# A change to a kernel

A Trainium2 kernel in raw Bass. Each change is traced through the code before it is run; then its result is given, and at the end why.

## The inputs

From the reference program:

~~~python
D_MODEL = 1024
BATCH = 1
SEQ = 512
DEPTH = 1
DEC_BATCH = 8
DEC_SEQ = 1
PAST_LEN = 2048
PAGE_SIZE = 128
HEAD_DIM = 64
MIX_WIDTH = D_MODEL
SGU_GROUPS = (MIX_WIDTH // 2) // HEAD_DIM
ATT_HEADS = (MIX_WIDTH // 2) // HEAD_DIM
SGU_WIDTH = SGU_GROUPS * HEAD_DIM
ATT_WIDTH = ATT_HEADS * HEAD_DIM
PROJ_COLS = 2 * SGU_WIDTH + 3 * ATT_WIDTH
CHUNK = 128
BLOCK = 128
DILATED_PATTERNS = ((128, 1), (512, 4), (2048, 16))
MAX_WINDOW = 2048
ROPE_THETA = 10000.0
N_EXPERT_GROUPS = 4
EXPERTS_PER_GROUP = 8
N_EXPERTS = N_EXPERT_GROUPS * EXPERTS_PER_GROUP
EXPERT_TOP_K = 2
D_EXPERT = 128
EPS = 1e-6
kernel_name = "hybrid_sgu_dilated_attn_hmoe_step"
_drawn_inputs = setup_inputs
def setup_inputs(seed: int = 0) -> dict:
    key = jax.random.key(seed)
    ks = jax.random.split(key, 20)
    f32 = jnp.float32
    nrm = lambda k, shape, scale: jax.random.normal(k, shape, f32) * scale
    buf = min(MAX_WINDOW, PAST_LEN)
    return {
        "x_prompt": nrm(ks[0], (BATCH, SEQ, D_MODEL), 1.0),
        "x_sample": nrm(ks[1], (DEC_BATCH, DEC_SEQ, D_MODEL), 1.0),
        "cache_win_k": nrm(ks[2], (DEPTH, DEC_BATCH, buf, ATT_HEADS, HEAD_DIM), 1.0),
        "cache_win_v": nrm(ks[3], (DEPTH, DEC_BATCH, buf, ATT_HEADS, HEAD_DIM), 1.0),
        "ln1_g": 1.0 + nrm(ks[4], (DEPTH, D_MODEL), 0.02),
        "w_in": nrm(ks[5], (DEPTH, D_MODEL, PROJ_COLS), D_MODEL ** -0.5),
        "sgu_norm_g": 1.0 + nrm(ks[6], (DEPTH, SGU_GROUPS, HEAD_DIM), 0.02),
        "sgu_w": nrm(ks[7], (DEPTH, SGU_GROUPS, CHUNK, CHUNK), CHUNK ** -0.5),
        "sgu_b": 1.0 + nrm(ks[8], (DEPTH, SGU_GROUPS, CHUNK), 0.02),
        "w_out": nrm(ks[9], (DEPTH, MIX_WIDTH, D_MODEL), MIX_WIDTH ** -0.5),
        "ln2_g": 1.0 + nrm(ks[10], (DEPTH, D_MODEL), 0.02),
        "w_router_group": nrm(ks[11], (DEPTH, D_MODEL, N_EXPERT_GROUPS), D_MODEL ** -0.5),
        "b_router_group": nrm(ks[12], (DEPTH, N_EXPERT_GROUPS), 0.01),
        "w_router_expert": nrm(ks[13], (DEPTH, D_MODEL, N_EXPERTS), D_MODEL ** -0.5),
        "b_router_expert": nrm(ks[14], (DEPTH, N_EXPERTS), 0.01),
        "w_gate": nrm(ks[15], (DEPTH, N_EXPERTS, D_MODEL, D_EXPERT), D_MODEL ** -0.5),
        "w_up": nrm(ks[16], (DEPTH, N_EXPERTS, D_MODEL, D_EXPERT), D_MODEL ** -0.5),
        "w_down": nrm(ks[17], (DEPTH, N_EXPERTS, D_EXPERT, D_MODEL), D_EXPERT ** -0.5),
        "lnf_g": 1.0 + nrm(ks[18], (D_MODEL,), 0.02),
    }
def setup_inputs(seed=0):
    import zlib
    import numpy as np
    out = dict(_drawn_inputs(seed))
    spreads = {}
    factors = {'sgu_norm_g': 2.786, 'ln2_g': 2.704, 'b_router_expert': 5.683, 'lnf_g': 2.908}
    for name, (base, spread) in spreads.items():
        noise = np.random.default_rng([zlib.crc32(name.encode()), seed]).standard_normal(out[name].shape)
        drawn = base * np.exp(spread * noise) if base else spread * noise
        out[name] = __import__('jax').numpy.asarray(drawn.astype(out[name].dtype))
    for name, factor in factors.items():
        out[name] = (out[name] * factor).astype(out[name].dtype)
    return out
~~~

## The kernel

This version passes the check below. Parts that the changes do not touch are left out, as marked.

~~~python
from contextlib import ExitStack
import numpy as np
import concourse.bass as bass
from concourse import mybir
F32 = mybir.dt.float32
I32 = mybir.dt.int32
F16 = mybir.dt.float16
ALU = mybir.AluOpType
ACT = mybir.ActivationFunctionType
AX = mybir.AxisListType.X
P = 128
D = 1024
KD = D // P
SEQ = 512
NS = 8
NT = SEQ // P + 1
HEADS, HD = 8, 64
W = HEADS * HD
PAST = 2048
DILATIONS = (1, 4, 16)
NPAT = len(DILATIONS)
NG, EPG = 4, 8
NE = NG * EPG
# ... lines 24 to 27 left out
TOTAL = ROUNDS * PAIRS
ROWS = SEQ + NS
# ... lines 30 to 32 left out
H_UP, W_UP = 16.0, 64.0
UNDO = 1.0 / (H_UP * W_UP)
P_UP, V_UP = 4096.0, 64.0
UNDO_PV = 1.0 / (P_UP * V_UP)
PIECES = 4
# ... lines 38 to 40 left out
C_ROPE = C_MASK + 4 * P
C_LTRI = C_ROPE + 2 * NT * HD
C_IOTA = C_LTRI + P
C_M100 = C_IOTA + TOTAL
C_ECODE = C_M100 + EPG
C_VAL = C_ECODE + NE
C_HM = C_VAL + 4 * NT
# ... lines 48 to 54 stand in the diff
    c = np.zeros((P, C_END), np.float32)
    r = np.arange(P)
# ... lines 57 to 65 left out
    for t in range(NT):
        pos = (t * P + r if t < NT - 1 else np.full(P, PAST)).astype(np.float32)
        ang = (pos[:, None] * inv[None, :]).astype(np.float32).astype(np.float64)
        at = C_ROPE + t * HD
# ... lines 70 to 76 left out
    for k in range(2):
        for t in range(NT):
            at = C_VAL + 2 * (k * NT + t)
# ... lines 80 to 82 left out
    for part in range(2):
        c[part * NS * HEADS + bh, C_HM + bh % HEADS] = 1
# ... lines 85 to 100 stand in the diff
    scalar = UNITS[n][0] in BY_SCALAR
# ... lines 102 to 109 stand in the diff
SPLIT = ("h", "att", "sgu")
def turned_out(n):
    split = TURNS[n][0] in SPLIT
    return split, sum((u[0] in SPLIT) == split for u in TURNS[:n + 1])
# ... lines 114 to 131 stand in the diff
    for _kind, _b, _part in fill_of(_n):
# ... lines 133 to 140 stand in the diff
    h2_dram = nc.dram_tensor("h2_rows", (ROWS, D), F32, kind="Internal").ap()
    q_dram = nc.dram_tensor("sample_q", (NS, W), F32, kind="Internal").ap()
    y2_dram = nc.dram_tensor("expert_rows", (2 * ROWS, D), F32, kind="Internal").ap()
    with ExitStack() as ctx:
        def sb(name, shape, dt=F32):
            return ctx.enter_context(nc.sbuf_tensor(name, shape, dt))
# ... lines 147 to 153 stand in the diff
        h2T = sb("h2T", [P, KD, P])
        gain = sb("gain", [P, D])
        gv = sb("gv", [P, 512])
        big = sb("big", [P, 4 * 6144])
        ident = sb("ident", [P, P])
# ... lines 159 to 165 stand in the diff
        negm = sb("negm", [P, 32])
        den = sb("den", [P, 32])
        stat = sb("stat", [P, 72])
        epsc = sb("epsc", [P, 1])
        flag = sb("flag", [P, 1], I32)
        def cut(base, at, *shape):
            n = int(np.prod(shape))
            v = base[:, at:at + n]
            if len(shape) == 2:
                return v.rearrange("p (a b) -> p a b", a=shape[0])
            if len(shape) == 3:
                return v.rearrange("p (a b c) -> p a b c", a=shape[0], b=shape[1])
            return v
# ... lines 179 to 181 left out
        val = small[:, o:o + 4 * NT].rearrange("p (a v) -> p a v", v=2)
        o += 4 * NT
# ... lines 184 to 190 stand in the diff
        qn = cut(big, 4608, 2, W)
        qs = cut(big, 5632, W)
# ... lines 193 to 204 left out
        vv = cut(big, 18432, NT, W)
# ... lines 206 to 212 left out
        hT = hflat[:, :].bitcast(F16).rearrange("p (a k n) -> p a k n", a=2, k=KD)
        wg = wflat[:, :].bitcast(F16).rearrange("p (s a k n) -> p s a k n", s=2, a=2, k=KD)
# ... lines 215 to 227 left out
        s_sb = cut(att, 0, 2, 512)
        p_sb = cut(att, 1024, 2, 512)
# ... lines 230 to 235 stand in the diff
        gvb = gv[:, 0:W]
        sall = gv[0:NS * HEADS, 0:NPAT * P + 1]
        at = [0]
# ... lines 239 to 271 left out
        banks = [ctx.enter_context(nc.psum_tensor(f"bank{i}", [P, 512], F32)) for i in range(8)]
        acc, tp, sbk, ptb, ovb = banks[0:2], banks[2:4], banks[4:6], banks[6], banks[7]
        x_in = [sem(f"x_in{t}") for t in range(NT)]
        gain_in = sem("gain_in")
        ident_in, rope_in, mask_in, consts_in, gv_in, wt_in, wt_mask = [
# ... lines 277 to 281 left out
        squares, h_ready = sem("squares"), sem("h_ready")
        tp_ready, tp_free_a, tp_free_d = sem("tp_ready"), sem("tp_free_scalar"), sem("tp_free_vector")
        turn_high, w_high, w_split, fin_high = sem("turn_high"), sem("w_high"), sem("w_split"), sem("fin_high")
        va_sum, va_root = sem("va_sum"), sem("va_root")
        acc_ready, free_d, free_a = sem("acc_ready"), sem("acc_free_vector"), sem("acc_free_scalar")
# ... lines 287 to 289 left out
        ones_set, eps_set, rooted = sem("ones_set"), sem("eps_set"), sem("rooted")
        prods, sums = sem("prods"), sem("sums")
        self_s, st_ready, sall_ready, sexp, sp_ready, stb_ready, ptm_zeroed, ptm_ready, sample_pv, heads_masked, fin_ready, fin_copied, v_high, v_split = [
            sem(n) for n in ("self_s", "st_ready", "sall_ready", "sexp", "sp_ready", "stb_ready", "ptm_zeroed", "ptm_ready",
                             "sample_pv", "heads_masked", "fin_ready", "fin_copied", "v_high", "v_split")]
        va_ready, sgu_s_ready = sem("va_ready"), sem("sgu_s_ready")
        sq2, h2_ready, r_done = sem("sq2"), sem("h2_ready"), sem("router_done")
        h2w = [sem(f"h2_written{t}") for t in range(NT)]
# ... lines 298 to 321 left out
        def free_wait(eng, n):
            if n >= 2:
                scalar, count = evacuated(n - 2)
                eng.wait_ge(free_a if scalar else free_d, count)
        def left(eng, unit):
            scalar, count = evacuated(UNIT[unit])
            eng.wait_ge(free_a if scalar else free_d, count)
        def wait_turned_out(eng, unit):
            split, count = turned_out(TURN[unit])
            eng.wait_ge(tp_free_d if split else tp_free_a, count)
# ... lines 332 to 338 left out
        def _(sp):
# ... lines 340 to 424 left out
            sp.wait_ge(h2w[0], 16)
            gate_up_loads(sp, 1, 2)
            down_load(sp, 1, 2)
            sp.wait_ge(h2w[1], 16)
            gate_up_loads(sp, 2, 4)
            down_load(sp, 2, 4)
            sp.wait_ge(out_v, 32)
# ... lines 432 to 438 stand in the diff
                used = n - 4 if n < 9 else n - 3
                before = (n - 2) % 4
                if n > 5:
                    sp.wait_ge(gu_in[1][before], weights(n - 1, before))
# ... lines 443 to 460 left out
            for t in LAST_ORDER:
                n = rows_of(t)
                for k in range(2):
                    at = k * ROWS + t * P
                    sp.dma_start(rows[0:n, t, k], y2_dram[at:at + n, :]).then_inc(rows_in[t], 16)
            for i, t in enumerate(LAST_ORDER):
                sp.wait_ge(y_ready, i + 1)
                sp.dma_start(yp[t] if t < NT - 1 else ys, x[0:rows_of(t), t, :]).then_inc(y_out, 16)
# ... lines 469 to 474 stand in the diff
            vp = v_prompt.rearrange("a b (t p) h d -> (a b p) t (h d)", p=P)
# ... lines 476 to 492 left out
            pool.dma_start(sgu_v_sample.rearrange("a b t h d -> (a b t) (h d)"), vn[0:NS, 4, :]).then_inc(out_s, 16)
# ... lines 494 to 503 stand in the diff
                pool.wait_ge(h2w[t], 16)
# ... lines 505 to 546 left out
        def _(act):
            act.dma_start(gain[:, :], ln1_g.partition_broadcast(P)).then_inc(gain_in, 16)
            act.dma_start(ident[:, :], const[:, C_IDENT:C_IDENT + P]).then_inc(ident_in, 16)
            def turn(unit, dst):
# ... lines 551 to 553 left out
                src = tp[TURN_BANK[n]][:, 0:4 * m].rearrange("p (c m) -> p c m", c=4)
                nc.scalar.activation(dst, src, ACT.Copy).then_inc(tp_free_a, 1)
            def turn_split(unit, dst):
                n = TURN[unit]
                m = dst.shape[-1]
                act.wait_ge(tp_ready, n + 1)
                src = tp[TURN_BANK[n]][:, 0:4 * m].rearrange("p (c m) -> p c m", c=4)
                nc.scalar.activation(dst, src, ACT.Copy, scale=H_UP).then_inc(turn_high, 1)
# ... lines 562 to 576 stand in the diff
                    act.wait_ge(tp_ready, 2 * (t - 1))
                n = rows_of(t)
                nc.scalar.activation(hbuf[0:n, t % 2, :], x[0:n, t, :], ACT.Square, scale=D ** -0.5,
                                     accum_out=stat[0:n, t:t + 1]).then_inc(squares, 1)
# ... lines 581 to 587 stand in the diff
            split_high(0, 0)
# ... lines 589 to 596 left out
            turn_h(4)
# ... lines 598 to 609 stand in the diff
                n, rows = UNIT[("va", t)], rows_of(t)
                act.wait_ge(acc_ready, n + 1)
                if t >= 1:
                    act.wait_ge(va_sum, t)
                z = acc[n % 2][0:rows, 0:W]
                nc.scalar.activation(vn[0:rows, t], z, ACT.Copy, scale=UNDO)
                nc.scalar.activation(sqt[0:rows], z, ACT.Square, scale=UNDO * HD ** -0.5).then_inc(free_a, 1)
# ... lines 617 to 626 stand in the diff
                if n >= 2:
# ... lines 628 to 630 left out
            def copy_pt(n):
# ... lines 632 to 635 left out
                nc.scalar.activation(pt_sb[:, n % 2, 0:width], ptb[:, 0:width], ACT.Copy).then_inc(pt_copied, 1)
            def high_v(b):
# ... lines 638 to 641 left out
                    act.wait_ge(sample_pv, b)
# ... lines 643 to 698 stand in the diff
            nc.scalar.activation(ex, ex, ACT.Exp).then_inc(eexp, 1)
            def high_e(n, slot, q):
# ... lines 701 to 703 left out
                nc.scalar.activation(esplit[q][:, 0], places[slot][:, q // 2, q % 2, :].rearrange("p (k f) -> p k f", k=KD),
                                     ACT.Copy, scale=W_UP).then_inc(e_high, 1)
# ... lines 706 to 767 left out
        def _(dve):
            steps = {dv: 0, dv_more: 0}
            def step(ins, chain=dv):
                steps[chain] += 1
# ... lines 772 to 789 stand in the diff
                                       in1=wg[:, n % 2, 0, 2 * i:2 * i + 2, :],
                                       op0=ALU.mult, op1=ALU.subtract).then_inc(w_split, 1)
            dve.wait_ge(gain_in, 16)
            def norm(t):
                n = rows_of(t)
                dve.wait_ge(rooted, t + 1)
# ... lines 796 to 798 left out
            def rope(kind, t):
                u = UNIT[(kind, t)]
                n = rows_of(t)
                dst = kn[0:n, t] if kind == "k" else (qn[0:n, t % 2] if t < NT - 1 else qs[0:n])
                z = acc[u % 2][0:n, 0:W].rearrange("p (h n) -> p h n", h=HEADS)
                d3 = dst.rearrange("p (h n) -> p h n", h=HEADS)
                t3 = rtmp[0:n].rearrange("p (h n) -> p h n", h=HEADS)
                half = HD // 2
                def tb(table, a, b):
                    return table[0:n, t, a:b].unsqueeze(1).to_broadcast([n, HEADS, b - a])
                dve.wait_ge(acc_ready, u + 1)
                if kind == "q" and 2 <= t < NT - 1:
                    dve.wait_ge(tp_ready, TURN[("q", t - 2)] + 1)
                V.tensor_tensor(d3, z, tb(cos, 0, HD), ALU.mult)
                V.tensor_tensor(t3[:, :, 0:half], z[:, :, half:HD], tb(sin, 0, half), ALU.mult)
                V.tensor_tensor(t3[:, :, half:HD], z[:, :, 0:half], tb(sin, half, HD), ALU.mult).then_inc(free_d, 1)
                dve.wait_ge(free_d, evacuated(u)[1])
                V.tensor_tensor(dst, dst, rtmp[0:n], ALU.add).then_inc(q_ready if kind == "q" else k_ready, 1)
                dve.wait_ge(q_ready if kind == "q" else k_ready, t + 1)
# ... lines 818 to 837 left out
            rope("q", 2)
# ... lines 839 to 847 stand in the diff
                    sum_prod(t - 2)
            pr = rtmp[0:NS]
            step(V.tensor_tensor(pr, qs[0:NS], kn[0:NS, 4], ALU.mult))
            V.tensor_reduce(stat[0:NS, 32:40], pr.rearrange("p (h n) -> p h n", h=HEADS), AX, ALU.add).then_inc(self_s, 1)
# ... lines 852 to 867 left out
            def va(t):
                n = rows_of(t)
                dst = vn[0:n, t]
                g3 = dst.rearrange("p (h n) -> p h n", h=HEADS)
                r8, y8 = stat[0:n, 48:56], stat[0:n, 56:64]
                left(dve, ("va", t))
                V.tensor_reduce(r8, sqt[0:n].rearrange("p (h n) -> p h n", h=HEADS), AX, ALU.add).then_inc(va_sum, 1)
                dve.wait_ge(va_root, t + 1)
                step(V.reciprocal(y8, r8))
                step(V.tensor_tensor(g3, g3, y8.unsqueeze(2).to_broadcast([n, HEADS, HD]), ALU.mult))
                V.tensor_tensor(dst, dst, gvb[0:n], ALU.mult).then_inc(va_ready, 1)
# ... lines 879 to 893 left out
            R = NS * HEADS
# ... lines 895 to 909 left out
            def sample_columns():
                dve.wait_ge(stb_ready, 1)
                dve.wait_ge(ptm_zeroed, 1)
                src = tp[1][:, 0:NPAT * R].rearrange("p (a r) -> p a r", a=NPAT)
# ... lines 914 to 921 left out
            def mix(j):
                u = UNIT[("mix", j)]
                dve.wait_ge(acc_ready, u + 1)
                for g in range(2):
                    cols_ = slice((2 * j + g) * HD, (2 * j + g + 1) * HD)
                    src = acc[u % 2][:, g * 256:(g + 1) * 256].rearrange("p (t n) -> p t n", t=4)
                    last = V.scalar_tensor_tensor(out=uu[:, 0:4, cols_], in0=src,
                                                  scalar=bcol[:, 2 * j + g:2 * j + g + 1], in1=uu[:, 0:4, cols_],
# ... lines 930 to 937 stand in the diff
                if n + 2 < len(TASKS):
# ... lines 939 to 947 left out
                for b in VALUE_AFTER.get(n, []):
# ... lines 949 to 956 stand in the diff
                    dve.wait_ge(consts_in, 128)
# ... lines 958 to 967 left out
            dve.wait_ge(sample_pv, NS)
# ... lines 969 to 976 stand in the diff
                split_low(6, i)
            def add_out(t, half):
                n, u = rows_of(t), UNIT[("out", 2 * t + half)]
                dve.wait_ge(acc_ready, u + 1)
                xh = x[0:n, t, half * 512:(half + 1) * 512]
                V.scalar_tensor_tensor(out=xh, in0=acc[u % 2][0:n, :], scalar=UNDO, in1=xh,
# ... lines 983 to 1000 stand in the diff
            def over_t(v, m):
# ... lines 1002 to 1088 left out
            def low_x(n, b):
                dve.wait_ge(x_high, n + 1)
                for c in range(2):
                    last = V.scalar_tensor_tensor(out=xsplit[:, b, 4 * c:4 * c + 4, 1, :],
# ... lines 1093 to 1149 left out
        def _(pe):
            T = nc.tensor
            def turns(unit, parts):
                n = TURN[unit]
                bank = TURN_BANK[n]
                if bank in TURN_BANK[:n]:
                    before = n - 1 - TURN_BANK[:n][::-1].index(bank)
                    wait_turned_out(pe, TURNS[before])
                m = parts[0].shape[0]
                for c, src in enumerate(parts):
                    ins = T.transpose(tp[bank][:, c * m:(c + 1) * m], src, ident[0:m, 0:m])
                ins.then_inc(tp_ready, 1)
            def quarter(rows, base=0):
                return [rows[:, base + c * P:base + (c + 1) * P] for c in range(4)]
# ... lines 1164 to 1168 left out
            def project(unit):
                kind, t = unit
                wait_turned_out(pe, ("h", 2 * t + 1))
                free_wait(pe, UNIT[unit])
                for k in range(KD):
                    if k % 2 == 0:
                        pe.wait_ge(w_split, PIECES * W_ORDER.index(kind) + k // 2 + 1)
                    part_of(unit, k)
            def three_passes(out, tokens, k, place, columns):
                for high_low, part in ((0, 0), (0, 1), (1, 0)):
# ... lines 1179 to 1184 stand in the diff
                ins = three_passes(acc[u % 2][0:n, 0:W], slice(t * P, t * P + n), k, W_ORDER.index(kind) % 2, slice(0, W))
                if k == KD - 1:
                    ins.then_inc(acc_ready, 1)
            def turn_qk(kind, t):
                pe.wait_ge(q_ready if kind == "q" else k_ready, t + 1)
# ... lines 1190 to 1206 stand in the diff
                    wait_turned_out(pe, ("k", NT - 2))
# ... lines 1208 to 1219 left out
            def pv(n):
# ... lines 1221 to 1230 left out
            R = NS * HEADS
# ... lines 1232 to 1238 left out
            def turn_probs():
# ... lines 1240 to 1242 left out
                T.matmul(tp[1][0:NS, NPAT * R:(NPAT + 1) * R], bind, diag, start=True, stop=True).then_inc(stb_ready, 1)
            def sample_values(b, p_):
                if p_ == 0:
# ... lines 1246 to 1257 stand in the diff
                    ins.then_inc(sample_pv, 1)
            def mix(j):
                u = UNIT[("mix", j)]
                free_wait(pe, u)
# ... lines 1262 to 1267 left out
                ins.then_inc(acc_ready, 1)
            def fill(kind, t, part):
                if kind == "pv":
                    sample_values(t, part)
                    return
# ... lines 1273 to 1278 stand in the diff
                part_of((kind, t), part)
            def turn_head(kind, t):
                if kind == "att":
                    pe.wait_ge(o_done, HEADS * (t + 1))
                else:
                    left(pe, ("mix", 3))
# ... lines 1285 to 1293 stand in the diff
                    scores(n + 2)
# ... lines 1295 to 1302 stand in the diff
                    turn_probs()
            def router(t):
                n = rows_of(t)
                wait_turned_out(pe, ("h2", 2 * t + 1))
                for k in range(KD):
                    ins = T.matmul(ptb[0:n, t * 36:(t + 1) * 36], h2T[:, k, 0:n], wr[:, k, :],
# ... lines 1309 to 1327 stand in the diff
            project_out(0, 0)
# ... lines 1329 to 1335 left out
            project_out(1, 0)
# ... lines 1337 to 1352 stand in the diff
                ins = T.matmul(acc[0][:, (t + 1) * NE:NT * NE], ones[:, :],
                               M[:, t:t + 1, :].to_broadcast([P, later, NE]), start=False, stop=t == NT - 2)
            ins.then_inc(ranks, 1)
            def table_sums(part, a, b):
                m = b - a
                pe.wait_ge(onehots, part + 1)
# ... lines 1359 to 1362 left out
                ins.then_inc(tabs, 1)
# ... lines 1364 to 1370 stand in the diff
                for k in range(KD):
# ... lines 1372 to 1394 left out
            def work(first, last):
# ... lines 1396 to 1406 left out
                rest = (last - start - 1) % 4 + 1
# ... lines 1408 to 1434 left out
def kernel(**inputs):
# ... lines 1436 to 1458 left out
    for name, v in feeds.items():
        v = np.ascontiguousarray(v)
        arrays["in_" + name] = v
        args.append(nc.dram_tensor("in_" + name, v.shape, mybir.dt.from_np(v.dtype), kind="ExternalInput").ap())
    for name, shape in outs:
        args.append(nc.dram_tensor("out_" + name, shape, F32, kind="ExternalOutput").ap())
# ... lines 1465 to 1467 left out
~~~

## The check

Each version is built for the chip and then run in the instruction-level simulator with its race detector on. The run must end, and the outputs must be finite and agree with the reference within bounds. A version can fail by a data race, a semaphore race, a deadlock, NaN or inf, wrong values, a read of memory that it has not written, or a refusal by the build. The simulator fills memory that was never written with NaN and refuses most reads of bytes that still belong to an earlier tile.

## Change 1, to the kernel above

~~~diff
--- before.py
+++ after.py
@@ -48,7 +48,8 @@
 C_BIND = C_HM + HEADS
 C_BINDT = C_BIND + NS
 C_VALID = C_BINDT + NS * HEADS
-C_END = C_VALID + 1
+C_SUM = C_VALID + 1
+C_END = C_SUM + NS
 def rows_of(t):
     return P if t < NT - 1 else NS
 def constants():
@@ -85,16 +86,17 @@
         c[part * NS * HEADS + bh, C_BIND + bh // HEADS] = 1
     c[bh // HEADS, C_BINDT + bh] = 1
     c[:NS, C_VALID] = 1
+    c[r[r % 32 < 2 * NS], C_SUM + r[r % 32 < 2 * NS] % NS] = 1
     return c
-TILES = range(NT)
-UNITS = [(_kind, t) for _kind in ("q", "k", "va", "v") for t in TILES]
-UNITS += [("u", t) for t in range(NT - 1)]
-UNITS += [("mix", j) for j in range(4)]
-UNITS += [("u", NT - 1)]
-OUT_ORDER = [(0, 0), (1, 0), (0, 1), (1, 1)] + [(t, h) for t in range(2, NT) for h in range(2)]
-UNITS += [("out", 2 * t + h) for t, h in OUT_ORDER]
+UNITS = [("q", t) for t in range(NT - 1)] + [("part", "q"), ("k", 0), ("q", NT - 1)]
+UNITS += [("k", t) for t in range(1, NT - 1)] + [("part", "k"), ("va", 0), ("k", NT - 1)]
+UNITS += [("va", t) for t in range(1, NT - 1)] + [("part", "va"), ("v", 0), ("va", NT - 1)]
+UNITS += [("v", t) for t in range(1, NT - 1)] + [("part", "v"), ("u", 0), ("v", NT - 1)]
+UNITS += [("u", t) for t in range(1, NT - 1)] + [("part", "u"), ("mix", 0), ("mix", 1), ("u", NT - 1), ("mix", 2), ("mix", 3)]
+UNITS += [("out", n) for n in (0, 2, 1, 3)] + [("part", "out0"), ("out", 4), ("out", 2 * NT - 2)]
+UNITS += [("part", "out1"), ("out", 5), ("out", 2 * NT - 1), ("out", 6), ("out", 7)]
 UNIT = {u: n for n, u in enumerate(UNITS)}
-BY_SCALAR = ("va", "v", "u")
+BY_SCALAR = ("va", "v", "u", "part")
 GROUP_AT = {"u": 0, "va": W, "q": 2 * W, "k": 3 * W, "v": 4 * W}
 W_ORDER = ["q", "k", "va", "v", "u"]
 def evacuated(n):
@@ -102,8 +104,9 @@
     return scalar, sum((u[0] in BY_SCALAR) == scalar for u in UNITS[:n + 1])
 TURNS = [("h", 2 * t + c) for t in range(NT) for c in range(2)]
 TURNS += [("q", t) for t in range(NT - 1)] + [("k", t) for t in range(NT - 1)]
-TURNS += [("att", 0), ("att", 1), ("sgu", 0), ("att", 2), ("sgu", 1), ("sgu", 2), ("sgu", 3), ("att", 3), ("sgu", 4)]
-TURNS += [("h2", 2 * t + c) for t in range(NT) for c in range(2)]
+TURNS += [("att", 0), ("att", 1), ("att", 2), ("sgu", 0), ("sgu", 1), ("sgu", 2), ("sgu", 3), ("att", 3), ("sgu", 4)]
+ROW_ORDER = [0, 1, 2, NT - 1, 3]
+TURNS += [("h2", 2 * t + c) for t in ROW_ORDER for c in range(2)]
 TURN_BANK = [n % 2 for n in range(TURNS.index(("att", 0)))] + [1] * 8
 TURN_BANK += [n % 2 for n in range(len(TURNS) - len(TURN_BANK))]
 TURN = {u: n for n, u in enumerate(TURNS)}
@@ -114,18 +117,28 @@
 LAST_ORDER = [NT - 1] + list(range(NT - 1))
 TASKS = [(i, h) for i in range(4) for h in range(HEADS)]
 FILL = []
-for _t in range(1, NT):
+for _t in range(1, NT - 1):
     FILL += [("v", _t, part) for part in range(KD)]
-for _b, _rest in enumerate(([("u", 0)], [("u", 1)], [("u", 2)], [("u", 3.0)], [("u", 3.5), ("mix", 0), ("mix", 1)],
-                            [("mix", 2), ("mix", 3), ("u", 4.0)], [("u", 4.5)], [])):
+FILL += [("part", "v", half) for half in range(2)]
+FILL += [("u", 0, part) for part in range(KD)] + [("sum", "v", 0)]
+for _b, _rest in enumerate(([("u", 1)], [("u", 2)], [("u", 3.0)], [("u", 3.5), ("part", "u"), ("mix", 0)],
+                            [("mix", 1), ("sum", "u")], [("mix", 2), ("mix", 3)], [], [])):
     FILL += [("pv", _b, part) for part in range(NPAT)]
     for _kind, _t in _rest:
-        FILL += [(_kind, int(_t), part) for part in range(1 if _kind == "mix" else KD)
-                 if isinstance(_t, int) or part // 4 == 2 * (_t % 1)]
+        if _kind == "u":
+            FILL += [("u", int(_t), part) for part in range(KD) if isinstance(_t, int) or part // 4 == 2 * (_t % 1)]
+        else:
+            FILL += [(_kind, _t, half) for half in range(2 if _kind == "part" else 1)]
 def fill_of(n):
     return FILL[len(FILL) * n // len(TASKS):len(FILL) * (n + 1) // len(TASKS)]
 def finished_in(n):
-    return [(kind, t) for kind, t, part in fill_of(n) if kind == "mix" or kind != "pv" and part == KD - 1]
+    done = []
+    for kind, t, part in fill_of(n):
+        if kind == "mix" or kind in ("u", "v") and part == KD - 1 or kind == "part" and part == 1:
+            done.append((kind, t))
+        elif kind == "sum":
+            done.append((t, NT - 1))
+    return done
 SPLIT_AFTER = {at + i: (group, i) for group, at in ((4, 5), (5, 13)) for i in range(PIECES)}
 VALUE_AFTER = {}
 for _n in range(len(TASKS)):
@@ -133,8 +146,8 @@
         if (_kind, _part) == ("pv", NPAT - 1) and _b + 1 < NS:
             VALUE_AFTER.setdefault(_n, []).append(_b + 1)
 VALUE_AFTER.setdefault(8, []).append(0)
-TURN_AFTER = {20: ("att", 0), 24: ("att", 1), 27: ("sgu", 0), 28: ("att", 2),
-              29: ("sgu", 1), 30: ("sgu", 2), 31: ("sgu", 3)}
+TURN_AFTER = {20: [("att", 0)], 24: [("att", 1)], 28: [("att", 2)], 29: [("sgu", 0)], 30: [("sgu", 1)],
+              31: [("sgu", 2), ("sgu", 3)]}
 def build(nc, x_prompt, x_sample, cache_k, cache_v, ln1_g, w_in, sgu_g, sgu_wt, sgu_w, sgu_bt, sgu_b,
           w_out, ln2_g, w_router, b_router, w_gate, w_up, w_down, lnf_g, const,
           y_prompt, y_sample, k_prompt, v_prompt, k_sample, v_sample, sgu_v_sample):
@@ -147,7 +160,7 @@
         def sem(name):
             return ctx.enter_context(nc.semaphore(name))
         x = sb("x", [P, NT, D])
-        hflat = sb("tokens_split", [P, KD * (SEQ + NS)])
+        hflat = sb("tokens_split", [P, KD * SEQ])
         wflat = sb("weights_split", [P, 2 * KD * W])
         att = sb("att", [P, 4096])
         vring = sb("vring", [P, 3072])
@@ -159,7 +172,8 @@
         ones = sb("ones", [P, P])
         ltri = sb("ltri", [P, P])
         iota = sb("iota", [P, TOTAL])
-        small = sb("small", [P, EPG + NE + 4 * NT + HEADS + NS + NS * HEADS + 1])
+        small = sb("small", [P, C_END - C_M100])
+        samples_split = sb("samples_split", [P, KD, 32], F16)
         sT = sb("sT", [P, NPAT, NS * HEADS])
         wr = sb("wr", [P, KD, NG + NE])
         rbias = sb("rbias", [P, NG + NE])
@@ -184,7 +198,8 @@
         hm2, bind2 = small[:, o:o + HEADS], small[:, o + HEADS:o + HEADS + NS]
         hm, bind = hm2[0:NS * HEADS], bind2[0:NS * HEADS]
         bindT = small[0:NS, o + HEADS + NS:o + HEADS + NS + NS * HEADS]
-        in_samples = small[:, o + HEADS + NS + NS * HEADS:]
+        in_samples = small[:, C_VALID - C_M100:C_SUM - C_M100]
+        fold = small[:, C_SUM - C_M100:C_END - C_M100]
         qT = cut(big, 0, 4, SEQ)
         kT = cut(big, 2048, 4, SEQ)
         mask = cut(big, 4096, 512)
@@ -230,6 +245,8 @@
         pt_sb = cut(att, 2048, 2, 512)
         qb = cut(att, 3072, 2, 512)
         rtmp = cut(att, 0, W)
+        part_in = gain[:, 0:W]
+        part_out = cut(att, 1024, 512)
         vr = cut(vring, 0, 2, NPAT, W)
         h2n = cut(vring, 0, 2, D)
         wt = h2T
@@ -432,7 +449,7 @@
             sp.wait_ge(h2w[2], 16)
             gate_up_loads(sp, 3, 6)
             down_load(sp, 3, 6)
-            sp.wait_ge(acc_ready, UNIT[("out", 2 * NT - 1)] + 1)
+            sp.wait_ge(acc_ready, UNIT[("out", 7)] + 1)
             gate_up_loads(sp, 4, 8)
             down_load(sp, 4, 8)
             for n in range(5, PAIRS):
@@ -469,6 +486,7 @@
             sp.wait_ge(y_out, 16 * NT)
         @block.gpsimd
         def _(pool):
+            nc.gpsimd.memset(samples_split[:, :, :], 0.0).then_inc(eps_set, 1)
             nc.gpsimd.memset(epsc[:], EPS).then_inc(eps_set, 1)
             nc.gpsimd.memset(ones[:], 1.0).then_inc(ones_set, 1)
             kp = k_prompt.rearrange("a b (t p) h d -> (a b p) t (h d)", p=P)
@@ -494,10 +512,10 @@
             left(pool, ("v", NT - 1))
             pool.dma_start(vp, vv[:, 0:4, :]).then_inc(out_v, 16)
             pool.dma_start(v_sample.rearrange("a b t h d -> (a b t) (h d)"), vv[0:NS, 4, :]).then_inc(out_v, 16)
-            for t in range(NT):
-                pool.wait_ge(h2_ready, t + 1)
-                pool.dma_start(h2_dram[t * P:t * P + rows_of(t), :], h2n[0:rows_of(t), t % 2, :]).then_inc(h2w[t], 16)
-            pool.wait_ge(acc_ready, UNIT[("out", 2 * NT - 1)] + 1)
+            for at, t in enumerate(ROW_ORDER):
+                pool.wait_ge(h2_ready, at + 1)
+                pool.dma_start(h2_dram[t * P:t * P + rows_of(t), :], h2n[0:rows_of(t), at % 2, :]).then_inc(h2w[t], 16)
+            pool.wait_ge(acc_ready, UNIT[("out", 7)] + 1)
             nc.gpsimd.memset(xg[:, :, :], 0.0).then_inc(zeroed, 1)
             pool.wait_ge(zeroed, 1)
             for t in range(NT):
@@ -562,15 +580,23 @@
             def split_high(n, i):
                 act.wait_ge(w_loaded[n][i], 16)
                 if n >= 2 and i == 0:
-                    act.wait_ge(acc_ready, UNIT[(W_ORDER[n - 2], NT - 1)] + 1)
+                    act.wait_ge(acc_ready, UNIT[("part", W_ORDER[n - 2])] + 1)
                 nc.scalar.activation(wg[:, n % 2, 0, 2 * i:2 * i + 2, :], pieces(n)[i], ACT.Copy,
                                      scale=W_UP).then_inc(w_high, 1)
+            def high(t, chunk):
+                if t == NT - 1:
+                    return samples_split[:, chunk:chunk + 4, 0:NS]
+                return hT[:, 0, chunk:chunk + 4, cols(t)]
             def cols(t):
                 return slice(t * P, t * P + rows_of(t))
+            def copy_part(kind, dst):
+                n = UNIT[("part", kind)]
+                act.wait_ge(acc_ready, n + 1)
+                nc.scalar.activation(dst, acc[n % 2][:, :], ACT.Copy).then_inc(free_a, 1)
             def root(sem_, count, v):
                 act.wait_ge(sem_, count)
                 nc.scalar.activation(v, v, ACT.Sqrt, bias=epsc[0:v.shape[0], :]).then_inc(rooted, 1)
-            act.wait_ge(eps_set, 1)
+            act.wait_ge(eps_set, 2)
             def square(t):
                 act.wait_ge(x_in[t], 16)
                 if t >= 2:
@@ -581,7 +607,7 @@
                 root(squares, t + 1, stat[0:n, t:t + 1])
             def turn_h(t):
                 for c in range(2):
-                    turn_split(("h", 2 * t + c), hT[:, 0, 4 * c:4 * c + 4, cols(t)])
+                    turn_split(("h", 2 * t + c), high(t, 4 * c))
             square(0)
             square(1)
             turn_h(0)
@@ -598,12 +624,17 @@
             for i in range(PIECES):
                 split_high(1, i)
             for t in range(NT - 1):
+                if t == 2:
+                    act.wait_ge(h_ready, NT)
+                    copy_part("q", part_in)
                 turn(("q", t), qT[:, :, cols(t)])
             def copy_unit(unit, dst):
                 n = UNIT[unit]
                 act.wait_ge(acc_ready, n + 1)
                 nc.scalar.activation(dst, acc[n % 2][0:dst.shape[0], 0:W], ACT.Copy, scale=UNDO).then_inc(free_a, 1)
             for t in range(NT - 1):
+                if t == 3:
+                    copy_part("k", part_in)
                 turn(("k", t), kT[:, :, cols(t)])
                 split_high(2, t)
             def va(t):
@@ -617,10 +648,12 @@
                 act.wait_ge(va_sum, t + 1)
                 r8 = stat[0:rows, 48:56]
                 nc.scalar.activation(r8, r8, ACT.Sqrt, bias=epsc[0:rows, :]).then_inc(va_root, 1)
-            for t in range(NT):
+            for t in range(NT - 1):
                 va(t)
-                if t < PIECES:
-                    split_high(3, t)
+                split_high(3, t)
+            copy_part("va", part_in)
+            copy_unit(("v", 0), vv[:, 0, :])
+            va(NT - 1)
             def exps(n):
                 width = P * (TASKS[n][0] + 1)
                 act.wait_ge(masked_s, n + 1)
@@ -643,56 +676,61 @@
                 nc.scalar.activation(vsplit[:, 0], vr[:, b % 2], ACT.Copy, scale=V_UP).then_inc(v_high, 1)
             def turn_head(kind, t):
                 act.wait_ge(acc_ready, UNIT[("u", t)] + 1)
-                chunks = slice(4, 8) if kind == "att" else slice(0, 4)
-                turn_split((kind, t), hT[:, 0, chunks, cols(t)])
+                turn_split((kind, t), high(t, 4 if kind == "att" else 0))
             exps(0)
-            copy_unit(("v", 0), vv[:, 0, :])
             for n in range(len(TASKS)):
                 copy_pt(n)
                 if n + 1 < len(TASKS):
                     exps(n + 1)
                 for kind, t in finished_in(n):
-                    if kind != "mix":
+                    if kind == "part":
+                        copy_part(t, part_in)
+                    elif kind != "mix":
                         copy_unit((kind, t), (vv if kind == "v" else uu)[0:rows_of(t), t, :])
                 if n in SPLIT_AFTER:
                     split_high(*SPLIT_AFTER[n])
                 for b in VALUE_AFTER.get(n, []):
                     high_v(b)
-                if n in TURN_AFTER:
-                    turn_head(*TURN_AFTER[n])
+                for head in TURN_AFTER.get(n, []):
+                    turn_head(*head)
                 if n == 5:
                     act.wait_ge(sall_ready, 1)
                     nc.scalar.activation(sall, sall, ACT.Exp, bias=stat[0:64, 11:12],
                                          accum_out=stat[0:64, 12:13]).then_inc(sexp, 1)
             turn_head("att", NT - 2)
             act.wait_ge(fin_ready, 1)
-            nc.scalar.activation(hT[:, 0, 4:8, cols(NT - 1)], ovb[:, 0:4 * NS].rearrange("p (c b) -> p c b", c=4),
+            nc.scalar.activation(high(NT - 1, 4), ovb[:, 0:4 * NS].rearrange("p (c b) -> p c b", c=4),
                                  ACT.Copy, scale=H_UP * UNDO_PV).then_inc(fin_high, 1)
             turn_head("sgu", NT - 1)
             for i in range(PIECES):
                 split_high(6, i)
-            act.wait_ge(h_ready, NT)
+            act.wait_ge(acc_ready, UNIT[("u", NT - 1)] + 1)
             act.dma_start(gain[:, :], ln2_g.partition_broadcast(P)).then_inc(gain_in, 16)
-            def square2(t):
+            def square2(at, t):
                 n = rows_of(t)
                 left(act, ("out", 2 * t + 1))
                 act.wait_ge(sample_pv, NS)
-                if t >= 2:
-                    act.wait_ge(h2w[t - 2], 16)
-                    act.wait_ge(tp_ready, TURN[("h2", 2 * (t - 2) + 1)] + 1)
-                nc.scalar.activation(h2n[0:n, t % 2, :], x[0:n, t, :], ACT.Square, scale=D ** -0.5,
+                if at >= 2:
+                    before = ROW_ORDER[at - 2]
+                    act.wait_ge(h2w[before], 16)
+                    act.wait_ge(tp_ready, TURN[("h2", 2 * before + 1)] + 1)
+                nc.scalar.activation(h2n[0:n, at % 2, :], x[0:n, t, :], ACT.Square, scale=D ** -0.5,
                                      accum_out=stat[0:n, 16 + t:17 + t]).then_inc(sq2, 1)
-                root(sq2, t + 1, stat[0:n, 16 + t:17 + t])
-            def turn_h2(t):
-                if t >= 1:
-                    act.wait_ge(r_done, t)
+                root(sq2, at + 1, stat[0:n, 16 + t:17 + t])
+            def turn_h2(at, t):
+                if at >= 1:
+                    act.wait_ge(r_done, at)
                 else:
                     act.wait_ge(acc_ready, UNIT[("mix", 3)] + 1)
                 for c in range(2):
                     turn(("h2", 2 * t + c), h2T[:, 4 * c:4 * c + 4, 0:rows_of(t)])
-            for t in range(NT):
-                square2(t)
-                turn_h2(t)
+            for at, t in enumerate(ROW_ORDER):
+                if t == 2:
+                    copy_part("out0", part_out)
+                if t == NT - 1:
+                    copy_part("out1", part_out)
+                square2(at, t)
+                turn_h2(at, t)
             act.wait_ge(gexp_in, 1)
             nc.scalar.activation(ge, ge, ACT.Exp).then_inc(gexp, 1)
             act.wait_ge(eexp_in, 1)
@@ -772,18 +810,24 @@
                 ins.then_inc(chain, 1)
                 dve.wait_ge(chain, steps[chain])
             V = nc.vector
-            def low(unit, dst):
+            def low(unit, t, chunk):
                 n = TURN[unit]
-                m = dst.shape[-1]
+                m = rows_of(t)
+                high, rest = parts_of(t, chunk)
                 dve.wait_ge(turn_high, turned_out(n)[1])
                 src = tp[TURN_BANK[n]][:, 0:4 * m].rearrange("p (c m) -> p c m", c=4)
-                V.scalar_tensor_tensor(out=dst[:, 1], in0=src, scalar=H_UP, in1=dst[:, 0],
+                V.scalar_tensor_tensor(out=rest, in0=src, scalar=H_UP, in1=high,
                                        op0=ALU.mult, op1=ALU.subtract).then_inc(tp_free_d, 1)
+            def parts_of(t, chunk):
+                chunks = slice(chunk, chunk + 4)
+                if t == NT - 1:
+                    return samples_split[:, chunks, 0:NS], samples_split[:, chunks, NS:2 * NS]
+                return hT[:, 0, chunks, cols(t)], hT[:, 1, chunks, cols(t)]
             def cols(t):
                 return slice(t * P, t * P + rows_of(t))
             def low_h(t):
                 for c in range(2):
-                    low(("h", 2 * t + c), hT[:, :, 4 * c:4 * c + 4, cols(t)])
+                    low(("h", 2 * t + c), t, 4 * c)
             def split_low(n, i):
                 dve.wait_ge(w_high, PIECES * n + i + 1)
                 V.scalar_tensor_tensor(out=wg[:, n % 2, 1, 2 * i:2 * i + 2, :], in0=pieces(n)[i], scalar=W_UP,
@@ -839,9 +883,10 @@
             for i in range(PIECES):
                 split_low(1, i)
             rope("q", 3)
-            rope("q", 4)
             for t in range(NT):
                 rope("k", t)
+                if t == 0:
+                    rope("q", NT - 1)
                 if t < PIECES:
                     split_low(2, t)
                 if t >= 2:
@@ -930,8 +975,7 @@
                                                   op0=ALU.add, op1=ALU.mult)
                 last.then_inc(free_d, 1)
             def low_head(kind, t):
-                chunks = slice(4, 8) if kind == "att" else slice(0, 4)
-                low((kind, t), hT[:, :, chunks, cols(t)])
+                low((kind, t), t, 4 if kind == "att" else 0)
             us, vs_ = uu[0:NS, 4], vn[0:NS, 4]
             tmp8 = sqt[0:NS]
             for n in range(len(TASKS)):
@@ -949,8 +993,8 @@
                     dve.wait_ge(v_high, b + 1)
                     V.scalar_tensor_tensor(out=vsplit[:, 1], in0=vr[:, b % 2], scalar=V_UP, in1=vsplit[:, 0],
                                            op0=ALU.mult, op1=ALU.subtract).then_inc(v_split, 1)
-                if n in TURN_AFTER:
-                    low_head(*TURN_AFTER[n])
+                for head in TURN_AFTER.get(n, []):
+                    low_head(*head)
                 if n in (1, 3):
                     sum_prod(NS - 2 + n // 2)
                 if n == 5:
@@ -969,8 +1013,9 @@
             V.tensor_tensor(h8(masked), h8(tp[0][:, :]), g8(hm2), ALU.mult).then_inc(heads_masked, 1)
             low_head("att", NT - 2)
             dve.wait_ge(fin_high, 1)
-            V.scalar_tensor_tensor(out=hT[:, 1, 4:8, cols(NT - 1)], in0=ovb[:, 0:4 * NS].rearrange("p (c b) -> p c b", c=4),
-                                   scalar=H_UP * UNDO_PV, in1=hT[:, 0, 4:8, cols(NT - 1)],
+            fin_high_part, fin_low_part = parts_of(NT - 1, 4)
+            V.scalar_tensor_tensor(out=fin_low_part, in0=ovb[:, 0:4 * NS].rearrange("p (c b) -> p c b", c=4),
+                                   scalar=H_UP * UNDO_PV, in1=fin_high_part,
                                    op0=ALU.mult, op1=ALU.subtract).then_inc(fin_copied, 1)
             low_head("sgu", NT - 1)
             for i in range(PIECES):
@@ -983,18 +1028,20 @@
                                        op0=ALU.mult, op1=ALU.add).then_inc(free_d, 1)
             add_out(0, 0)
             add_out(1, 0)
-            for t in range(NT):
+            for at, t in enumerate(ROW_ORDER):
                 n = rows_of(t)
-                if t >= 2:
+                if t in (2, 3):
                     add_out(t, 0)
+                if t == 2:
+                    add_out(NT - 1, 0)
                 add_out(t, 1)
                 left(dve, ("out", 2 * t + 1))
                 if t == 0:
                     dve.wait_ge(gain_in, 32)
-                dve.wait_ge(rooted, NT + t + 1)
+                dve.wait_ge(rooted, NT + at + 1)
                 step(V.reciprocal(stat[0:n, 16 + t:17 + t], stat[0:n, 16 + t:17 + t]))
                 V.scalar_tensor_tensor(
-                    out=h2n[0:n, t % 2, :].rearrange("p (k q) -> p k q", k=KD),
+                    out=h2n[0:n, at % 2, :].rearrange("p (k q) -> p k q", k=KD),
                     in0=x[0:n, t, :].rearrange("p (q k) -> p k q", k=KD), scalar=stat[0:n, 16 + t:17 + t],
                     in1=gain[0:n, :].rearrange("p (q k) -> p k q", k=KD),
                     op0=ALU.mult, op1=ALU.mult).then_inc(h2_ready, 1)
@@ -1179,6 +1226,21 @@
                     ins = T.matmul(out, hT[:, high_low, k, tokens], wg[:, place, part, k, columns],
                                    start=k == 0 and high_low + part == 0, stop=k == KD - 1 and high_low == 1)
                 return ins
+            def sample_part(kind, place, half):
+                u = UNIT[("part", kind)]
+                if half == 0:
+                    free_wait(pe, u)
+                for part in range(2):
+                    for j in range(4):
+                        ins = T.matmul(acc[u % 2][32 * j:32 * j + 32, :], samples_split[:, 4 * half + j, :],
+                                       wg[:, place, part, 4 * half + j, :],
+                                       start=half + part == 0, stop=half + part == 2)
+                if half == 1:
+                    ins.then_inc(acc_ready, 1)
+            def sample_sum(unit, src):
+                u = UNIT[unit]
+                free_wait(pe, u)
+                T.matmul(acc[u % 2][0:NS, :], fold, src, start=True, stop=True).then_inc(acc_ready, 1)
             def part_of(unit, k):
                 kind, t = unit
                 u, n = UNIT[unit], rows_of(t)
@@ -1190,17 +1252,27 @@
                 turns((kind, t), quarter(qn[:, t % 2] if kind == "q" else kn[:, t]))
             turn_h(0)
             turn_h(1)
-            for t in range(NT):
+            for t in range(NT - 1):
                 project(("q", t))
                 if t + 2 < NT:
                     turn_h(t + 2)
                 if t >= 2:
                     turn_qk("q", t - 2)
+            wait_turned_out(pe, ("h", 2 * NT - 1))
+            for half in range(2):
+                sample_part("q", 0, half)
+            turn_qk("q", 2)
             project(("k", 0))
-            turn_qk("q", NT - 2)
-            for t in range(1, NT):
+            pe.wait_ge(consts_in, 128)
+            left(pe, ("part", "q"))
+            sample_sum(("q", NT - 1), part_in)
+            turn_qk("q", 3)
+            for t in range(1, NT - 1):
                 project(("k", t))
                 turn_qk("k", t - 1)
+            for half in range(2):
+                sample_part("k", 1, half)
+            turn_qk("k", NT - 2)
             def scores(n):
                 i, h = TASKS[n]
                 if n == 0:
@@ -1246,12 +1318,12 @@
                     pe.wait_ge(v_split, b + 1)
                     if b == 0:
                         pe.wait_ge(ptm_ready, 1)
-                        left(pe, ("v", NT - 1))
                 first, last = b + p_ == 0, b == NS - 1 and p_ == NPAT - 1
                 if not last:
                     T.matmul(tp[0][:, :], ptm[:, p_, b, :, :], vsplit[:, 0, p_, :], start=first, stop=False)
                 ins = T.matmul(tp[0][0:R, :], ptm[:, p_, b, 0, :], vsplit[:, 1, p_, :], start=False, stop=False)
                 if last:
+                    left(pe, ("v", NT - 1))
                     T.matmul(tp[0][0:R, :], own, vv[0:NS, NT - 1, :], start=False, stop=False)
                     ins = T.matmul(tp[0][:, :], ptm[:, p_, b, :, :], vsplit[:, 0, p_, :], start=False, stop=True)
                 if p_ == NPAT - 1:
@@ -1273,6 +1345,13 @@
                 if kind == "mix":
                     mix(t)
                     return
+                if kind == "part":
+                    sample_part(t, W_ORDER.index(t) % 2, part)
+                    return
+                if kind == "sum":
+                    left(pe, ("part", t))
+                    sample_sum((t, NT - 1), part_in)
+                    return
                 if part == 0:
                     free_wait(pe, UNIT[(kind, t)])
                     pe.wait_ge(w_split, PIECES * (W_ORDER.index(kind) + 1))
@@ -1285,9 +1364,16 @@
                 turns((kind, t), quarter((attn if kind == "att" else uu)[:, t]))
             scores(0)
             scores(1)
-            for t in range(NT):
+            for t in range(NT - 1):
                 project(("va", t))
+                if t == 0:
+                    left(pe, ("part", "k"))
+                    sample_sum(("k", NT - 1), part_in)
+            for half in range(2):
+                sample_part("va", 0, half)
             project(("v", 0))
+            left(pe, ("part", "va"))
+            sample_sum(("va", NT - 1), part_in)
             for n in range(len(TASKS)):
                 turn_p(n)
                 if n + 2 < len(TASKS):
@@ -1295,8 +1381,8 @@
                 for piece in fill_of(n):
                     fill(*piece)
                 pv(n)
-                if n in TURN_AFTER:
-                    turn_head(*TURN_AFTER[n])
+                for head in TURN_AFTER.get(n, []):
+                    turn_head(*head)
                 if n == 5:
                     turn_scores()
                 if n == 8:
@@ -1309,19 +1395,17 @@
                                    start=k == 0, stop=k == KD - 1)
                 ins.then_inc(r_done, 1)
             def h2_turns(t):
-                pe.wait_ge(h2_ready, t + 1)
+                at = ROW_ORDER.index(t)
+                pe.wait_ge(h2_ready, at + 1)
                 for c in range(2):
-                    turns(("h2", 2 * t + c), quarter(h2n[0:rows_of(t), t % 2, :], c * 512))
+                    turns(("h2", 2 * t + c), quarter(h2n[0:rows_of(t), at % 2, :], c * 512))
             def project_out(t, half):
                 n = rows_of(t)
                 u = UNIT[("out", 2 * t + half)]
                 free_wait(pe, u)
                 pe.wait_ge(w_split, PIECES * (6 + half))
                 wait_turned_out(pe, ("sgu", t))
-                if t == NT - 1:
-                    pe.wait_ge(fin_copied, 1)
-                else:
-                    wait_turned_out(pe, ("att", t))
+                wait_turned_out(pe, ("att", t))
                 for k in range(KD):
                     ins = three_passes(acc[u % 2][0:n, :], slice(t * P, t * P + n), k, (5 + half) % 2, slice(0, 512))
                 ins.then_inc(acc_ready, 1)
@@ -1337,16 +1421,31 @@
             project_out(0, 1)
             project_out(1, 1)
             h2_turns(0)
-            for t in range(2, NT):
-                project_out(t, 0)
-                router(t - 2)
-                project_out(t, 1)
-                h2_turns(t - 1)
-            router(NT - 2)
+            pe.wait_ge(fin_copied, 1)
+            wait_turned_out(pe, ("sgu", NT - 1))
+            for half in range(2):
+                sample_part("out0", 1, half)
+            project_out(2, 0)
+            left(pe, ("part", "out0"))
+            sample_sum(("out", 2 * NT - 2), part_out)
+            router(0)
+            h2_turns(1)
+            for half in range(2):
+                sample_part("out1", 0, half)
+            project_out(2, 1)
+            left(pe, ("part", "out1"))
+            sample_sum(("out", 2 * NT - 1), part_out)
+            router(1)
+            h2_turns(2)
+            project_out(3, 0)
+            router(2)
             h2_turns(NT - 1)
+            project_out(3, 1)
             router(NT - 1)
+            h2_turns(3)
+            router(3)
             pe.wait_ge(picks, 1)
-            left(pe, ("out", 2 * NT - 1))
+            left(pe, ("out", 7))
             ins = T.matmul(acc[0][:, 0:NT * NE], ltri[:, :], M[:, :, :], start=True, stop=False)
             for t in range(NT - 1):
                 later = NT - 1 - t
@@ -1364,7 +1463,7 @@
             for t in range(NT):
                 ins = T.matmul(acc[1][:, 256:256 + NE], ones[:, :], M[:, t, :], start=t == 0, stop=t == NT - 1)
             ins.then_inc(cnt_ready, 1)
-            wait_turned_out(pe, ("h2", 2 * NT - 1))
+            wait_turned_out(pe, ("h2", 7))
             table_sums(0, 0, PAIRS)
             def turn_x(n, b):
                 pe.wait_ge(x_landed[b], gathered(n, b))
~~~

### Trace

1. The diff in order.
 - `C_SUM`/`C_END`: NS more constant columns, a 0/1 fold matrix.
 - `UNITS`, `BY_SCALAR`: new "part" units, sample units moved; sets acc banks and the counts on `free_a`, `free_d`.
 - `TURNS`, `ROW_ORDER`: h2 rows in order 0,1,2,4,3.
 - `FILL`, `finished_in`, `TURN_AFTER`: new "part" and "sum" pieces.
 - `hflat` shrinks to `KD * SEQ`; `samples_split` is added; `small` is resized; `fold`, `part_in` (over `gain`) and `part_out` (over `att`) are new.
 - SP/Pool: memset of `samples_split`, new acc_ready thresholds, h2 stores by `at`.
 - ACT: `high`, `copy_part`, eps_set 2, moved copies, gain reload wait, `square2`/`turn_h2` by position.
 - DVE: `parts_of`, rope order, `low`, the add_out loop.
 - PE: `sample_part`, `sample_sum`, new orders in projections and output projection.

2. Is the sample arithmetic kept? `samples_split` holds high in columns 0:8, low in 8:16 and zeros to 31. `sample_part` writes `acc[u % 2][32*j:32*j+32, :]`, so j = 0..3 give four quadrants. `start=half + part == 0` is the first write in each quadrant. The Trainium skill's PSUM page clears bits per bank and written quadrant, so the four starts do not clear one another. Each quadrant sums chunks j and 4+j with both weight parts. `fold` has a one where r % 32 < 16, in column (r % 32) % 8, so four high and four low rows fold into each sample. The scale stays H_UP*W_UP and the consumers keep UNDO.

3. Who initialises columns 16:32? Pool's memset increments eps_set first, epsc second, and ACT waits `eps_set, 2` before its first `turn_h`. DVE's low write follows turn_high, and PE waits `wait_turned_out(pe, ("h", 2 * NT - 1))`. That chain covers every writer.

4. Do the issue orders match `UNITS`? q0..q3 are 0..3, part q 4, k0 5, q4 6. PE issues them so. DVE runs rope k0 and then q4, matching the free_d counts. ACT increments free_a as part q, part k, va0..va3, part va, v0, va4, which is also the scalar order in `UNITS`. The sum for q4 goes to bank 0 after `left(pe, ("part", "q"))`. Its wait on consts_in 128 depends on loads whose issue lines are left out.

5. Is `part_in` safe over `gain`? The first copy waits `h_ready, NT`, after all norms. Later copies wait the next part's acc_ready, which PE reaches after the previous sum. The ln2 reload waits acc_ready of ("u", 4), the last reader. Closed.

6. FILL: 35 pieces through the v sum, then 24 pv, 24 u, 2 part u, 4 mix, 1 sum: 90. `fill_of(9)` covers 25..27: part v half 1 and u0's first pieces. Group 4's weights split after tasks 5..8, in time. `fill_of(12)` is 33..35: u0 ends, the v sum runs, pv0 starts; ACT copies part v in loop 9. Last stretch: n=25 ends u3 and part u, n=26 has mix0, n=28 the u sum, n=29 mix2 and mix3. mix3's free_wait is u4, copied in ACT loop 28; sgu0 turns at the end of n=29 after `left(pe, ("mix", 3))`. No cycle shows in the printed lines.

7. Weight slots: `split_high` waits for "part" of the group two earlier. Part k and v use place 1, part va and u place 0, out0 place 1, out1 place 0. These agree with `(5 + half) % 2`.

8. Does the output phase progress? PE's printed order is: `project_out(0, 1)`, `project_out(1, 1)`, `h2_turns(0)`, `sample_part("out0", 1, half)`, `project_out(2, 0)`, `left(pe, ("part", "out0"))`, `sample_sum(("out", 2 * NT - 2), part_out)`, `router(0)`, `h2_turns(1)`. `left` waits on free_a, since "part" is in `BY_SCALAR`. The scalar units up to part out0 are va 5, v 5, u 5 and parts q, k, va, v, u, out0: the wait needs 21. Before out0, ACT has given 20. The twenty-first comes only from `copy_part("out0", part_out)`.

9. ACT's loop by hand. at=0, t=0: `square2` waits left of out 1, which DVE's `add_out(0, 1)` supplies; `turn_h2(0, 0)` waits mix 3 and the turns of `h2_turns(0)`, both available. at=1, t=1: `square2(1, 1)` waits left of out 3, supplied by `add_out(1, 1)`. Then `turn_h2(1, 1)` executes `act.wait_ge(r_done, at)` with at=1. Only at=2, t=2 would reach `copy_part("out0", part_out)`.

10. Who raises r_done to 1? The only increment is `ins.then_inc(r_done, 1)` in `router`, and its first call is `router(0)`, which PE issues after the wait of step 8. So PE waits for free_a 21 from ACT's third trip, while ACT's second trip waits for r_done 1 from PE beyond that wait. Could another engine raise free_a? The printed increments of free_a are all ACT's, in `va`, `copy_unit` and `copy_part`. Could ACT pass the wait? Even with r_done at 1, the same `turn_h2(1, 1)` needs tp_ready from `h2_turns(1)`, also behind PE's wait. The Trainium skill's PSUM page states that the ScalarE queue is strict FIFO, so the copy cannot overtake, and PE's matmuls stay in program order.

11. Part out1 has a similar shape: PE wants it before `router(1)`, while ACT's at=2 `turn_h2` waits r_done 2 before the t = 4 copy. It is never reached.

12. The arithmetic, initialisation and earlier orderings closed. The cycle in steps 8 to 10 holds on every schedule, with no data dependence, so the run is forecast to stop with PE waiting on free_a and ACT on r_done.

Verdict before the run: it deadlocks (chance of passing: 3 in 100).

### Result

The version deadlocked.

~~~text
DeadlockException: Deadlock detected!
simulate(): machine quiescent with 7 timeline(s) still parked — deadlock:
  Core 0: PE waits for ACT, ACT waits for PE.
  The program has branches, so an instruction said to be still to come may never run.
  Core 0: PE is stuck at I-4529 (EventSemaphore, just before kernel.py:1243): acc_free_scalar (Sem159) is 20 and must be >= 21. ACT I-1256 (Activation, kernel.py:595) would add 1, but comes 3 instructions after I-1251, where ACT is stuck; 1 more instruction would add to it.
  Core 0: ACT is stuck at I-1251 (EventSemaphore, just before kernel.py:573): router_done (Sem192) is 0 and must be >= 1. PE I-4539 (Matmult, kernel.py:1394) would add 1, but comes 9 instructions after I-4529, where PE is stuck; 4 more instructions would add to it.
  Core 0: DVE is stuck at I-2493 (TensorScalarPtr, kernel.py:1027): acc_ready (Sem157) is 40 and must be >= 41. PE I-4530 (Matmult, kernel.py:1243) would add 1, but comes 1 instruction after I-4529, where PE is stuck; 5 more instructions would add to it.
  Core 0: SP is stuck at I-203 (DMACopy, kernel.py:351): h2_written2 (Sem195) is 0 and must be >= 16. PL I-440 (DMACopy, kernel.py:517) would add 16, but PL is stuck at it.
  Core 0: PL is stuck at I-440 (DMACopy, kernel.py:517): h2_ready (Sem191) is 2 and must be >= 3. DVE I-2500 (TensorScalarPtr, kernel.py:1043) would add 1, but comes 4 instructions after I-2493, where DVE is stuck; 2 more instructions would add to it.
~~~

## Trying a fix

Steps 8 to 10 found this cycle. PE's line has acc_free_scalar 20 against 21, the count owed by `copy_part("out0", part_out)`; ACT's line has router_done 0 against 1, owed by `router(0)`. Step 11 names the twin at `copy_part("out1", part_out)`. Each copy must precede the `turn_h2` that needs the router behind it, so both move one trip earlier.

~~~diff
--- before.py
+++ after.py
@@ -726,7 +726,7 @@
                     turn(("h2", 2 * t + c), h2T[:, 4 * c:4 * c + 4, 0:rows_of(t)])
             for at, t in enumerate(ROW_ORDER):
+                if t == 1:
+                    copy_part("out0", part_out)
                 if t == 2:
-                    copy_part("out0", part_out)
-                if t == NT - 1:
                     copy_part("out1", part_out)
                 square2(at, t)
~~~

Part out0 needs only `h2_ready` 1 and the first output units, all supplied before ACT's second trip. Part out1 needs `h2_ready` 2 and `add_out(2, 0)`, supplied before its third. The order on free_a stays, and part out1's acc_ready follows the sum that reads `part_out`. The later routers and turns also close in row order. What remains is a hidden overlap of `att` or an expert load with the new order, in left-out lines; that is the smaller risk. Chance of passing: 82 in 100.

The patched version passed the check.

The run bears out that moving both copies removes the deadlock; it tested neither move alone, and the patched version was not run on a chip. The patch cures the fault and keeps the change. Part out0 does not need "only `h2_ready` 1 and the first output units": PE also waits for `fin_copied` and for the turn of ("sgu", 4). ACT's `square2(1, 1)` now waits behind the out0 copy; by the printed order, placing the copy between `square2(1, 1)` and `turn_h2(1, 1)` would also do. The expert-load risk was a guess.

## Why change 1 failed

An engine that runs in order must issue a copy before any wait that is met only by work its consumer issues after waiting for that copy. The rule comes from the code and the message. Before the change ACT evacuated no `acc` bank in this loop, only the transposes of the h2 rows: DVE's `add_out` evacuated every output unit, so PE reached each router without waiting on `free_a` for a copy in this loop. A chip would hang as well: the waits can never be met, and the Trainium skill's hang page lists unsatisfiable semaphore waits as a cause (not run).

The trace in hindsight. The forecast was right, and by the true cause; steps 8 to 10 decided it and hold. Step 12's "earlier orderings closed" claims more than the trace had shown: step 4 had left the `consts_in` wait resting on left-out lines, and no step examined whether `part_out`, which shares bytes of `att` with `p_sb`, is safe there. The failing run reached PE's out0 wait, so the `consts_in` wait was met, and the patched version passed with `part_out` in use. Step 11's second cycle was real in the printed order; the patched version moves that copy too, though no run tested it alone. The recounted FILL total of 90 and its task ranges hold.

To carry over. When an engine is given a new copy that another engine waits for, list each engine's issue order around it and check that no wait the copying engine passes before the copy can be met only by work that its consumer issues after waiting for that copy, directly or through a third engine; repeat this for each such copy.
